# A change to a kernel

A Trainium2 kernel in raw Bass. Each change is traced through the code before it is run; then its result is given, and at the end why.

## The inputs

From the reference program:

~~~python
D_MODEL = 1024
BATCH = 1
SEQ = 1024
DEPTH = 1
CHUNK = 64
PLE_DIM = 256
EPS = 1e-6
A_HEADS = 4
A_DK = 128
A_DV = 128
A_WIDTH = A_HEADS * A_DV
B_HEADS = 8
B_HD = 64
B_WIDTH = B_HEADS * B_HD
B_LEFT_CHUNKS = 8
B_BAND = (B_LEFT_CHUNKS + 1) * CHUNK
MAX_REL = 128
N_REL = 2 * MAX_REL + 1
D_FF = ((8 * D_MODEL // 3 + 255) // 256) * 256
IN_SIZES = (A_HEADS * A_DK, A_HEADS * A_DK, A_WIDTH, A_WIDTH,
            B_WIDTH, B_WIDTH, B_WIDTH,
            D_MODEL, D_MODEL)
D_IN = sum(IN_SIZES)
DEPTH_2 = 2
N_A = max(1, DEPTH_2 // 2)
N_B = DEPTH_2 - N_A
D_RNN = 1280
RNN_BLOCKS = 10
RNN_BW = D_RNN // RNN_BLOCKS
CONV_WIDTH = 4
LRU_C = 8.0
N_HEADS = 8
QK_NOPE = 128
QK_ROPE = 64
V_DIM = 128
KV_RANK = 256
Q_RANK = 384
ROPE_THETA = 10000.0
Q_BLOCK = 128
ATTN_SCALE = (QK_NOPE + QK_ROPE) ** -0.5
_drawn_inputs = setup_inputs
def setup_inputs(seed=0):
    out = dict(first_inputs(seed))
    for name, value in second_inputs(seed + 1).items():
        if name != "x":
            out[name + "_2"] = value
    return out
def setup_inputs(seed=0):
    import zlib
    import numpy as np
    out = dict(_drawn_inputs(seed))
    spreads = {}
    factors = {'norm_mix_g': 6.799,
     'hgrn_onorm_g': 8.0,
     'attn_qnorm_g': 8.0,
     'attn_knorm_g': 8.0,
     'attn_rel_bias': 6.69,
     'norm_ffn_g': 6.873,
     'norm_ple_g': 8.0,
     'norm_a_2': 6.205,
     'b_rg_2': 8.0,
     'b_ig_2': 8.0,
     'norm_kv_2': 8.0,
     'kv_norm_2': 8.0,
     'norm_b_2': 8.0,
     'q_norm_2': 8.0,
     'final_norm_2': 2.838}
    for name, (base, spread) in spreads.items():
        noise = np.random.default_rng([zlib.crc32(name.encode()), seed]).standard_normal(out[name].shape)
        drawn = base * np.exp(spread * noise) if base else spread * noise
        out[name] = __import__('jax').numpy.asarray(drawn.astype(out[name].dtype))
    for name, factor in factors.items():
        out[name] = (out[name] * factor).astype(out[name].dtype)
    return out
~~~

## The kernel

This version passes the check below. Parts that the changes do not touch are left out, as marked.

~~~python
import numpy as np
from contextlib import ExitStack
import concourse.bass as bass
from concourse import mybir
F32 = mybir.dt.float32
F32R = mybir.dt.float32r
ACT = mybir.ActivationFunctionType
ALU = mybir.AluOpType
AX = mybir.AxisListType
P = 128
D = 1024
S = 1024
HALF = 512
EPS = 1e-6
DC = D // P
A_HEADS = 4
HEADS_B = 8
HD_B = 64
D_FF = 2816
FF_GROUPS = (8, 8, 6)
# ... lines 21 to 25 left out
LEVELS = (64, 32, 16, 8, 4, 2, 1)
NT = S // P
G_MIX, G_FFN, G_PLE, G_A, G_KV, G_B, G_FIN = 0, 8, 16, 24, 32, 40, 48
# ... lines 29 to 41 left out
STAGE = {}
_u = _t = 0
for _name, _n, _T, _C in STREAM:
    STAGE[_name] = (_u, _t, _n, _T, _C)
# ... lines 46 to 51 left out
    H, r = n // 8, n % 8
# ... lines 53 to 57 left out
CG = GH * P
# ... lines 59 to 73 left out
def source_of(u):
    for stage in ("za0", "za1"):
        u0, _, n, _, _ = STAGE[stage]
        if u0 <= u < u0 + n:
            return ZA_SOURCE[ZA_ORDER[(u - u0) // 2]] + GH * int(stage[2]) + (u - u0) % 2
    for stage in GATE_FIRST:
        u0, _, n, _, _ = STAGE[stage]
        if u0 <= u < u0 + n:
            return 12 + gate_unit(stage, u - u0)
    if FF_UNIT <= u < FF_UNIT + 2 * FF:
        return u + 8 * ff_group((u - FF_UNIT) // 2)[0]
    for g in range(3):
        u0, _, n, _, _ = STAGE[f"dn{g}"]
        if u0 <= u < u0 + n:
            return FF_UNIT + 2 * sum(FF_GROUPS[:g + 1]) + 8 * g + u - u0
    for stage, first in (("zqk", 0), ("zv", 8)):
        u0, _, n, _, _ = STAGE[stage]
        if u0 <= u < u0 + n:
            return first + u - u0
    return u
BAND_UNITS = 8
FF = D_FF // P
# ... lines 96 to 100 left out
FF_ORDER += [(n, p) for n in range(2, FF) for p in PRODUCTS]
PRODUCT_INDEX = {item: k for k, item in enumerate(FF_ORDER)}
def product_index(n, p):
    return PRODUCT_INDEX[n, p]
# ... lines 105 to 111 stand in the diff
    return 4 * ((g + s + 1) % 2) + q
def block_before(b):
    return max((e for e in range(b) if BLOCK_PLACE[e] == BLOCK_PLACE[b]), default=None)
def block_freed(b):
    e = block_before(b)
    return product_index(FF - 1, (5, 3, 6)[BLOCK_PLACE[b]]) if e is None else down_index(e // 7, e % 7, 3)
def block_is_late(b):
    e = block_before(b)
# ... lines 120 to 126 stand in the diff
    g = 0 if m < 8 else 1 if m < 16 else 2
    return g, m - 8 * g
def half_of(h):
    return slice(h * HALF, (h + 1) * HALF)
def items_of(eng, n, body, start=0):
    first = start // 2
# ... lines 133 to 146 left out
def await_at_least(eng, semaphore, count):
    if not isinstance(count, int) or count > 0:
        eng.wait_ge(semaphore, count)
def fused_kernel(nc, a):
    ctx = ExitStack()
    with ctx:
        def sem(name):
            return ctx.enter_context(nc.semaphore(name))
        BASE = (nc.sbuf_base + 31) // 32 * 32
        REG = 32768
        def at(name, shape, off, dt=F32):
            return nc.alloc_sbuf_tensor_at(name, shape, dt, offset=BASE + off)
# ... lines 159 to 164 left out
        MISC = RING + 24576
        rstd = at("rstd", [P, S], MISC)
        sq = at("squares", [P, 2, S], MISC + 4096)
        acc = at("square_sum", [P, S], MISC + 12288)
# ... lines 169 to 174 left out
        def V(c, n=1):
            return vec[:, c:c + n]
# ... lines 177 to 179 left out
        def full(name, region, dt=F32, kib=0, chunks=8):
            return at(name, [P, chunks, S], R(region, kib), dt)
        def f32(t):
            return t.bitcast(F32)
# ... lines 184 to 219 left out
        x2 = full("x_mid", 2)
# ... lines 221 to 229 left out
        gate_sq, first_copy, up_late = sq[:, 0], sq[:, 1, 0:HALF], sq[:, 1, HALF:S]
        up_early = acc[:, 0:HALF]
        act_raw = full("act_raw", 0)
        block_places = [[at(f"act_block{k}_{part}", [P, 4, HALF], R(r, kib + 8 * i), F32R) for i, part in enumerate(("high", "low"))]
                        for k, (r, kib) in enumerate(((1, 0), (1, 16), (3, 0)))]
        act_corner = at("act_corner", [P, 4, HALF], R(3, 16))
        units_early, units_late = at("down_units_early", [P, 2, 1024], R(3, 24)), at("down_units_late", [P, 4, 1024], R(4, 16))
        row_sums, row_changes = at("down_row_sums", [P, 4, HALF], R(4, 0)), at("down_row_changes", [P, 4, HALF], R(4, 8))
# ... lines 238 to 244 stand in the diff
        yH, yL = full("rnn_y_high", 2, F32R, 0, RB), full("rnn_y_low", 3, F32R, 8, RB)
        conv = at("rnn_conv", [P, S], MISC + 4096)
        convH, convL = at("rnn_conv_high", [P, S], MISC + 8192, F32R), at("rnn_conv_low", [P, S], R(4, 16), F32R)
# ... lines 248 to 250 left out
        w_riH, w_riL = [at(f"rnn_gate_weights_{n}", [P, 2 * P], R(4, k), F32R) for n, k in (("high", 30), ("low", 31))]
        x4 = full("x_late", 0)
# ... lines 253 to 285 left out
        s_h = sem("chunk_high")
        s_l = sem("chunk_low")
# ... lines 288 to 294 left out
        s_bsq, s_bsum, s_bln, s_brstd, s_bn = [sem(f"head_norm_{n}") for n in ("square", "sum", "ln", "rstd", "done")]
        s_vT, s_vt = sem("v_transposed"), sem("v_by_token")
        s_bconst, s_bias, s_biased = sem("band_constants"), sem("bias_masked"), sem("band_scores_biased")
        s_hg, s_ha, s_hp, s_hk, s_hscan = sem("hgrn_gate_silu"), sem("hgrn_softplus"), sem("hgrn_logf"), sem("hgrn_k"), sem("hgrn_scan")
        s_lD, s_lE, s_lQ, s_lS, s_lP = [sem(f"level_{n}") for n in ("difference", "decay", "qk", "scores", "placed")]
        s_hm, s_hclear = sem("level_masks_loaded"), sem("hgrn_attn_cleared")
        s_eb, s_qe, s_kb, s_ke, s_kd = [sem(f"state_{n}") for n in ("exp_b", "q", "k_difference", "exp_k", "k")]
        s_iT, s_iTe = sem("values_transposed"), sem("values_by_token")
        s_hT, s_hTe = sem("keys_transposed"), sem("keys_by_token")
        s_hU, s_hst, s_hO, s_hOe = sem("state_update"), sem("state_new"), sem("hgrn_o"), sem("hgrn_o_read")
        s_h2, s_hn, s_hrstd, s_hw = sem("o_squared"), sem("o_summed"), sem("o_rstd"), sem("o_normed")
        s_hout, s_oh, s_ol = sem("o_gated"), sem("branch_high"), sem("branch_low")
        s_gin = [sem(f"gates_in{j}") for j in range(2)]
# ... lines 308 to 314 stand in the diff
        s_wri, s_wrh, s_wrl = sem("gate_weights_loaded"), sem("gate_weights_high"), sem("gate_weights_low")
        s_ri, s_sg, s_ix, s_a, s_T, s_rs, s_rw = [sem(f"rnn_{n}") for n in ("products", "sigmoid", "ix", "a", "tanh", "sqrt", "chain")]
        s_yg, s_yh, s_yl = sem("rnn_y"), sem("rnn_y_high"), sem("rnn_y_low")
        s_xs5, s_xld5, s_cconst = sem("x_spilled_2"), sem("x_reloaded_2"), sem("mla_constants")
        s_c2, s_cs, s_crstd, s_cw, s_cwh, s_cwl = [sem(f"latent_{n}") for n in ("square", "sum", "rstd", "chain", "high", "low")]
# ... lines 320 to 322 left out
        s_krH, s_krL, s_qrH, s_qrL = [sem(f"{n}_rope_{part}") for n in "kq" for part in ("high", "low")]
        s_qnH = sem("nope_high")
        s_y7h, s_y7l = sem("mla_y_high"), sem("mla_y_low")
        class Continued:
            def __init__(self, semaphore, start):
                self.semaphore, self.start = semaphore, start
            def at(self, count):
                return self.semaphore, self.start + count
        weight_sum, weight_low = Continued(s_lD, 28), Continued(s_kb, 4)
        weight_high, copied = Continued(s_lE, 28), Continued(s_hOe, 16)
        product_done, result_read, result_scaled = Continued(s_hO, 16), Continued(s_lP, 36), Continued(s_lQ, 28)
        result_sum = Continued(s_hw, 8)
# ... lines 335 to 341 stand in the diff
        last_squares, last_sums = Continued(s_first_high, 1), Continued(s_first_low, 1)
        block = ctx.enter_context(nc.Block())
        def base(stage):
            u0, t0, n, T, C = STAGE[stage]
            return u0, t0, n * T, MM_PER_UNIT // (2 * T)
        def mm_count(stage, item, h):
            u0, _, _, inc = base(stage)
# ... lines 349 to 384 left out
        def down_unit(m):
            return w_staged[:, m] if m < 2 else units_early[:, m - 2] if m < 4 else units_late[:, m - 4]
        def down_unit_loaded(g, m):
            if m < 2:
# ... lines 389 to 395 stand in the diff
                return (row_sums if p == 5 else row_changes)[:, q, 0:width]
            first = 0 if p in (1, 7) else width
            return down_unit(q if p in (1, 2, 3) else q + 4)[:, first:first + width]
        def down_slot(g, s, q):
            place = slice(q % 2 * HALF, q % 2 * HALF + DOWN_CHUNKS[g] * P)
            return [w[:, q // 2, place] for w in (w_high, w_low)]
        def act_block(g, second, late):
            kh = DOWN_CHUNKS[g]
            return act_raw[:, second * kh:(second + 1) * kh, half_of(late)]
        def corner_block_of(g):
            return act_corner[:, 0:DOWN_CHUNKS[g]]
        def block_source(b):
            g, p = b // 7, DOWN_STEPS[b % 7]
            return corner_block_of(g) if p == 6 else act_block(g, *{1: (0, 0), 2: (1, 0), 5: (0, 0), 7: (0, 1), 3: (1, 1), 4: (1, 0)}[p])
        def block_split(b):
            return [t[:, 0:DOWN_CHUNKS[b // 7]] for t in block_places[BLOCK_PLACE[b]]]
        def block_changed(g, which):
# ... lines 413 to 420 stand in the diff
                u = 2 * i + j
                await_at_least(sp, s_split, u - 1)
                sp.dma_start(w_staged[:, j], a["weights"][bass.ds(u - shift, 1)].rearrange("u p n -> p (u n)")).then_inc(s_load[j], 16)
            def load_columns(u, unit, chunks, width, first, n, place, signal):
                j = u % 2
                src = a["weights"][unit][:, 0:chunks * width].rearrange("p (c n) -> p c n", c=chunks)[:, :, first:first + n]
                pitch = n if place is None else HALF
                start = 0 if place is None else place
                dst = w_staged[:, j, 0:chunks * pitch].rearrange("p (c n) -> p c n", c=chunks)[:, :, start:start + n]
                sp.dma_start(dst, src).then_inc(signal, 16)
            def load_mla_pair(p):
                g, k = p // 2, p % 2
                u = STAGE[f"uqr{p}"][0]
                sp.wait_ge(s_split, u - 1)
                load_columns(u, K_UNIT + 4 + 3 * g, 3, 2 * P, k * P, P, None, s_load[u % 2])
                u += 1
                sp.wait_ge(s_split, u - 1)
                sp.dma_start(w_staged[:, u % 2], a["weights"][K_UNIT + 5 + 3 * g + k]).then_inc(s_load[u % 2], 16)
                u += 1
                sp.wait_ge(s_split, u - 1)
                load_columns(u, K_UNIT + g, 2, HALF, k * 2 * P, 2 * P, 0, s_load[u % 2])
                load_columns(u, K_UNIT + 2 + g, 2, HALF, k * 2 * P, 2 * P, 2 * P, s_value_load)
            def load_unit(u):
                await_at_least(sp, s_split, u - 1)
                sp.dma_start(w_staged[:, u % 2], a["weights"][source_of(u)]).then_inc(s_load[u % 2], 16)
            def store_gates(stage, t):
                for h in range(2):
                    sp.wait_ge(s_free[bank_of(stage, t, h)], use_of(stage, 0, t) + 1)
                    sp.dma_start(a["gates"][gate_unit(stage, t)][:, half_of(h)], gate_stage(stage)[:, h]).then_inc(s_gst[h], 16)
            load_unit(0)
            for k in range(4):
                sp.dma_start(x1[:, 2 * k], a["xT"][:, 2 * k]).then_inc(s_xe[k], 16)
                sp.dma_start(x1[:, 2 * k + 1], a["xT"][:, 2 * k + 1]).then_inc(s_x[k], 16)
# ... lines 454 to 460 left out
            def load_pair(n):
                if n == 1:
                    sp.wait_ge(s_mm, MM_PER_UNIT * FF_UNIT)
                if n >= 2:
                    sp.wait_ge(*weight_low.at(product_index(n - 2, 4) + 1))
                for i in range(2):
                    u = FF_UNIT + 2 * n + i
                    if n == 0:
                        sp.wait_ge(s_split, u - 1)
                    sp.dma_start(staged(n, i), a["weights"][source_of(u)]).then_inc(pair_loaded[n % 2][i], 16)
            def store_act(m):
                sp.wait_ge(s_act, 2 * m + 2)
                sp.dma_start(act_scratch(m), tmp[:]).then_inc(act_stored.semaphore, 16)
            def load_act(m):
                g, r = ff_group(m)
                sp.wait_ge(*act_stored.at(16 * (m + 1 if g < 2 else FF)))
                if g:
                    sp.wait_ge(*block_low.at(17 + 7 * (g - 1) + (5 if r < 4 else 7)))
                else:
                    sp.wait_ge(*product_done.at(product_index(FF - 1, 1 if r < 4 else 2) + 1))
# ... lines 481 to 496 stand in the diff
                load_pair(n + 2)
                store_act(n)
            u0 = STAGE["dn0"][0]
            for m in range(2):
                load_down_unit(0, m)
# ... lines 502 to 515 stand in the diff
                load_mla_pair(p)
            items_of(sp, K_UNIT + 20, lambda i, j: load(i, j, 2), K_UNIT + 12)
            items_of(sp, LOADS, lambda i, j: load(i, j, 10), K_UNIT + 20)
            for n, h in enumerate((1, 0)):
                for first, last in ((0, 2), (2, 4), (4, 6), (6, 7), (7, 8)):
                    sp.wait_ge(s_fin, DC * n + last)
                    sp.dma_start(a["outT"][:, first:last, half_of(h)], out_sb[:, first:last, half_of(h)]).then_inc(s_out, 16)
            sp.wait_ge(s_out, 10 * 16)
        @block.gpsimd
        def _(pool):
# ... lines 526 to 532 left out
            def split_low(i, j):
                pool.wait_ge(s_wh, 2 * i + j + 1)
                nc.gpsimd.tensor_tensor(w_low[:, j], w_staged[:, j], f32(w_high[:, j]), ALU.subtract).then_inc(s_split, 1)
# ... lines 536 to 543 left out
            def level_difference(g, n):
# ... lines 545 to 549 left out
                size, part = LEVELS[n // 2], half_part(n % 2)
                b_ = hb[:, part].rearrange("p (n w) -> p n w", w=2 * size)
                nc.gpsimd.tensor_tensor(hd[:, part].rearrange("p (n w) -> p n w", w=2 * size), b_,
                                        b_[:, :, size - 1:size].broadcast_to([P, 4 * CG // (2 * size), 2 * size]), ALU.subtract).then_inc(s_lD, 1)
# ... lines 554 to 587 left out
            def weight_lowered(n, p):
                k = product_index(n, p)
                pool.wait_ge(*weight_high.at(k + 1))
                H, L = weight_slot(k)
# ... lines 592 to 600 left out
            def change_of_all(n):
                if n == 1 or n >= 3:
                    pool.wait_ge(*weight_low.at(product_index(n - 1, 6) + 1))
                weight_summed(weight_sums_of(n)[:, 1], weight_source(n, 1), weight_sums_of(n)[:, 0], ALU.subtract, 4 * n + 1)
            def changed_in_place(n):
                A11, A12, A21 = [weight_source(n, p) for p in (1, 2, 7)]
                pool.wait_ge(*weight_low.at(product_index(n, 2) + 1))
# ... lines 608 to 636 left out
                    weight_lowered(n, p)
            def down_lowered(g, s, q):
                k = down_index(g, s, q)
# ... lines 640 to 664 stand in the diff
            pool.wait_ge(s_split, FF_UNIT + 2 * FF + 24)
            u0 = STAGE["proj"][0]
            for u in (u0, u0 + 1):
                pool.wait_ge(s_load[u % 2], 16 * (u // 2 + 1 - FF // 2 - 9))
                pool.wait_ge(*product_done.at(down_index(2, 6, 1 + 2 * (u - u0)) + 1))
                nc.gpsimd.tensor_copy(w_high[:, u % 2], w_staged[:, u % 2]).then_inc(s_wh, 1)
                pool.wait_ge(s_wh, u + 1)
                nc.gpsimd.tensor_tensor(w_low[:, u % 2], w_staged[:, u % 2], f32(w_high[:, u % 2]), ALU.subtract).then_inc(s_split, 1)
# ... lines 673 to 717 left out
        def _(pe):
# ... lines 719 to 766 left out
            def low(q):
                return lambda r: (s_l, 8 * q + r + 1)
# ... lines 769 to 774 stand in the diff
            def projected(stage, t, h, first=0, last=DC):
                bank, tok, slot = projection_bank(stage, t, h), half_of(h), (STAGE[stage][0] + t) % 2
                if first == 0:
                    if h == 0:
                        pe.wait_ge(s_split, STAGE[stage][0] + t + 1)
# ... lines 780 to 1000 left out
            def product(n, p):
# ... lines 1002 to 1030 left out
            def down_product(g, s, q):
# ... lines 1032 to 1043 left out
                added = s in (2, 4, 5, 6)
# ... lines 1045 to 1114 left out
            def mla_matmuls(m, i_tile, pitch, chunks, column, high_low, h):
                bank, slot = mla_bank(m), i_tile % 2
                H, L = high_low
# ... lines 1118 to 1248 left out
        def _(act):
# ... lines 1250 to 1299 left out
            def forget_logarithm(g, k, steps=(0, 1, 2)):
                zf, zq, part = z[g]["f"], z[g]["q"], half_part(k)
# ... lines 1302 to 1343 left out
            for g in range(2):
# ... lines 1345 to 1372 left out
                for c in range(NT):
                    part = slice(c * CG, (c + 1) * CG)
# ... lines 1375 to 1469 left out
            def block_heightened(p, c, scale=1.0):
                H = blocks[p][0]
# ... lines 1472 to 1563 left out
            def block_high_of(b):
                g, s = b // 7, b % 7
                act.wait_ge(*product_done.at(block_freed(b) + 1))
                if s < 2:
                    for r in range(s * DOWN_CHUNKS[g], (s + 1) * DOWN_CHUNKS[g]):
                        act.wait_ge(*act_loaded(8 * g + r))
                elif s != 5:
                    act.wait_ge(*block_changed(g, {2: "corner", 3: "change", 4: "late", 6: "less"}[s]))
                nc.scalar.activation(block_split(b)[0], block_source(b), ACT.Copy).then_inc(block_high.semaphore, 1)
# ... lines 1573 to 1593 stand in the diff
            unit_heightened(0, 0, 1)
            block_high_of(1)
# ... lines 1596 to 1621 stand in the diff
                act.wait_ge(s_free[bank_of("pleg", j, 1)], use_of("pleg", i, j) + 1)
                nc.scalar.activation(tmp[:], tmp[:], ACT.Sigmoid).then_inc(s_sig, 1)
                act.wait_ge(s_pz, m + 1)
                await_at_least(act, s_l, m + (8 * 3 - 1))
                nc.scalar.activation(sq[:, j], chunk_of(x2, m), ACT.Square)
                nc.scalar.activation(chunk_of(h4H, m), chunk_of(x2, m), ACT.Copy, scale=vec[:, bass.ds(m + G_A, 1)]).then_inc(s_h, 1)
                act.dma_start(chunk_of(a["x_spill_rnn"], m), chunk_of(x2, m)).then_inc(s_xs3, 16)
# ... lines 1629 to 1633 left out
            def y_high(n):
                act.wait_ge(s_yg, n + 1)
                nc.scalar.activation(chunk_of(yH, n), chunk_of(rgate, n), ACT.Copy).then_inc(s_yh, 1)
            def rnn_decay(n):
# ... lines 1638 to 1643 left out
                nc.scalar.activation(chunk_of(xb, n), r_buf[:], ACT.Exp, scale=derived_of(1)).then_inc(s_a, 1)
                act.wait_ge(s_a, n + 1)
                nc.scalar.activation(r_buf[:], r_buf[:], ACT.Tanh, scale=derived_of(11)).then_inc(s_T, 1)
# ... lines 1647 to 1652 left out
            def rnn_block(n):
# ... lines 1654 to 1656 left out
                nc.scalar.activation(w_riH[:], w_ri[:, n] if static else w_ri[:, bass.ds(n, 1)], ACT.Copy).then_inc(s_wrh, 1)
# ... lines 1658 to 1734 left out
            def mla_normed(n):
                q, nk = n % 4, mla.items[n][2]
                act.wait_ge(mla.inverted, n + 1)
                nc.scalar.activation(mla.probs[:, n % 2, 0:nk * P], mla.probs[:, n % 2, 0:nk * P], ACT.Copy,
                                     scale=stat[:, 12 + q:13 + q]).then_inc(s_normed, 1)
# ... lines 1740 to 1781 left out
        def _(dve):
            def low_of(L, source, H):
                return nc.vector.tensor_tensor(L, source, f32(H), ALU.subtract)
# ... lines 1785 to 1858 left out
            def log_forget(g, k):
                zf, zi, zq, part = z[g]["f"], z[g]["i"], z[g]["q"], half_part(k)
# ... lines 1861 to 1863 left out
            def log_key(g, k):
                zf, zi, zq, part = z[g]["f"], z[g]["i"], z[g]["q"], half_part(k)
# ... lines 1866 to 1923 left out
            def place(g, m):
                size = LEVELS[m // 2]
                late = lambda t: t.rearrange("p g (n two s) -> p g n two s", two=2, s=size)[:, :, :, 1]
# ... lines 1927 to 1955 left out
            def o_gated(g, q):
                part = slice(q * 2 * CG, (q + 1) * 2 * CG)
# ... lines 1958 to 2115 left out
            def scaled_difference(out, x, scale, subtracted):
                return nc.vector.scalar_tensor_tensor(out=out, in0=x, scalar=scale, in1=subtracted, op0=ALU.mult, op1=ALU.subtract)
            def raw(p, c):
                return raw_blocks[p][:, c]
            def block_lowered(p, c, scale=1.0):
                H, L = blocks[p]
# ... lines 2122 to 2134 left out
            for m in range(DC):
                c, early, late = m % 4, half_of(0), half_of(1)
# ... lines 2137 to 2148 left out
                else:
                    scaled_difference(blocks[2][1][:, c], x2[:, m, early], gain(m), f32(blocks[2][0][:, c]))
                    second = scaled_difference(blocks[3][1][:, c], x2[:, m, late], gain(m), f32(blocks[3][0][:, c]))
# ... lines 2152 to 2165 left out
            def result(n, p, out, other):
                dve.wait_ge(*product_done.at(product_index(n, p) + 1))
                nc.vector.tensor_tensor(out, ps[:, product_bank(n, p)], other, ALU.add).then_inc(result_read.semaphore, 1)
                dve.wait_ge(*result_read.at(5 * n + {2: 1, 3: 2, 6: 3, 7: 4, 4: 5}[p]))
            def summed(out, first, second):
                nc.vector.tensor_tensor(out, first, second, ALU.add).then_inc(result_sum.semaphore, 1)
# ... lines 2172 to 2195 left out
            def ff_pair_early(n):
                gate_early = gate_sq[:, half_of(0)]
                result(n, 4, up_early, first_copy)
# ... lines 2199 to 2228 stand in the diff
                dve.wait_ge(*product_done.at(down_index(g, s, q) + 1))
# ... lines 2230 to 2249 stand in the diff
                result(0, 2, gate_early, first_copy)
                for c in range(4):
                    block_lowered(4, c)
# ... lines 2253 to 2267 left out
                dve.wait_ge(*weight_low.at(product_index(1, 6) + 1))
# ... lines 2269 to 2295 left out
                nc.vector.tensor_tensor(tmp[:, half_of(0)], gate_early, up_early, ALU.mult).then_inc(s_act, 1)
            first_pair()
            for n in range(1, FF - 1):
# ... lines 2299 to 2315 stand in the diff
                        dve.wait_ge(s_ph, c + 1)
# ... lines 2317 to 2334 stand in the diff
                for h in range(2):
                    read("pleg", i, j, h, lambda p: nc.vector.tensor_tensor(tmp[:, half_of(h)], p, rstd[:, half_of(h)], ALU.mult))
                dve.wait_ge(s_sig, m + 1)
                nc.vector.tensor_tensor(tmp[:], tmp[:], chunk_of(proj, m), ALU.mult).then_inc(s_pc, 1)
                dve.wait_ge(s_pc, m + 1)
                nc.vector.tensor_tensor(chunk_of(x2, m), chunk_of(x2, m), tmp[:], ALU.add).then_inc(s_pz, 1)
            split_x(3, x2, h4H, h4L, G_A, ple_add)
# ... lines 2342 to 2347 left out
            def recurrence(n, between=None):
                dve.wait_ge(s_rs, n + 1)
                nc.vector.scalar_tensor_tensor(out=r_buf[:], in0=chunk_of(xb, n), scalar=1.0, in1=r_buf[:],
                                               op0=ALU.add, op1=ALU.mult).then_inc(s_rw, 1)
# ... lines 2352 to 2356 left out
                nc.vector.tensor_tensor_scan(out=r_buf[:], data0=xb[:].rearrange("p c t -> p (c t)")[:, bass.ds(n * S, S)], data1=i_buf[:], initial=0.0,
                                             op0=ALU.mult, op1=ALU.add).then_inc(s_rw, 1)
# ... lines 2359 to 2361 left out
            def y_low(n):
                dve.wait_ge(s_yh, n + 1)
                low_of(chunk_of(yL, n), chunk_of(rgate, n), chunk_of(yH, n)).then_inc(s_yl, 1)
# ... lines 2365 to 2464 left out
            def mla_read(m):
# ... lines 2466 to 2479 left out
                elif i in (2, 4, 12, 13, 6, 7, 14, 15):
                    h = {2: 0, 4: 1, 12: 0, 13: 1, 6: 0, 7: 1, 14: 0, 15: 1}[i]
                    H, L = (q_nopeH, q_nopeL) if i in (2, 4, 12, 13) else (k_nopeH, k_nopeL)
# ... lines 2483 to 2674 left out
~~~

## The check

Each version is built for the chip and then run in the instruction-level simulator with its race detector on. The run must end, and the outputs must be finite and agree with the reference within bounds. A version can fail by a data race, a semaphore race, a deadlock, NaN or inf, wrong values, a read of memory that it has not written, or a refusal by the build. The simulator fills memory that was never written with NaN and refuses most reads of bytes that still belong to an earlier tile.

## Change 1, to the kernel above

~~~diff
--- before.py
+++ after.py
@@ -105,7 +105,7 @@
 DOWN_STEPS = (1, 2, 6, 5, 7, 3, 4)
 DOWN_CHUNKS = (4, 4, 3)
 BLOCKS = 7 * len(DOWN_CHUNKS)
-BLOCK_PLACE = (0, 1, 2, 0, 1, 2, 0, 2, 0, 1, 2, 0, 1, 2, 1, 2, 0, 1, 2, 0, 1)
+BLOCK_PLACE = (0, 1, 2) * 6 + (0, 1, 0)
 def down_index(g, s, q):
     return 7 * FF + 28 * g + 4 * s + q
 def down_bank(g, s, q):
@@ -120,7 +120,7 @@
     return e is not None and e == b - 2
 def down_target(s, q):
     return {0: (q, 0), 1: (q, 0), 2: (q, 1), 3: (q + 4, 1), 4: (q + 4, 1), 5: (q, 1), 6: (q + 4, 0)}[s]
-HALVES_READY = (1, 4, 5, 6)
+EARLY_LOWS = 2
 def product_bank(n, p):
     return PRODUCT_BANKS[product_index(n, p) % 6]
 def ff_group(m):
@@ -238,7 +238,7 @@
         h2H, h2L = full("h_ple_high", 3, F32R), full("h_ple_low", 4, F32R)
         proj = full("ple_proj", 0)
         p_in = full("p_in", 0, F32, 0, 2)
-        pH, pL = full("p_high", 0, F32R, 24, 2), full("p_low", 1, F32R, 0, 2)
+        pH, pL = full("p_high", 0, F32R, 24, 2), full("p_low", 1, F32R, 16, 2)
         h4H, h4L = full("h_rnn_high", 0, F32R), full("h_rnn_low", 1, F32R)
         xb = full("rnn_in", 2, F32, 0, RB)
         rgate = full("rnn_gate", 3, F32, 8, RB)
@@ -308,7 +308,7 @@
         s_mg, s_mgh, s_mgl = sem("merged"), sem("merged_high"), sem("merged_low")
         s_x2 = sem("x_mid_loaded_then_p")
         s_silu, s_act = sem("silu"), sem("act")
-        s_psq, s_psum = sem("ple_half_squared"), sem("ple_half_summed")
+        s_psq, s_psum = sem("ple_squared"), sem("ple_summed")
         s_ph, s_pl, s_sig, s_pc, s_pz = [sem(f"ple_{n}") for n in ("high", "low", "sigmoid", "product", "added")]
         s_xs3 = sem("x_spilled")
         s_rg, s_cv, s_ch, s_cl = sem("rnn_gate_silu"), sem("conv_chain"), sem("conv_high"), sem("conv_low")
@@ -335,7 +335,7 @@
         act_stored, pair_loaded = Continued(s_hm, 16), [s_load, s_gin]
         block_raw, block_high, block_low, corner_term = Continued(s_hst, 14), Continued(s_h2, 16), Continued(s_hout, 8), Continued(s_iTe, 8)
         output_read = Continued(s_l, 52)
-        row_sum, units_loaded = Continued(s_hw, 8 + 3 * FF), [Continued(t, 8) for t in (s_vT, s_vt, s_hT, s_hTe)]
+        row_sent, late_loaded, negated = [Continued(t, 8) for t in (s_vT, s_vt, s_hT, s_hTe)], Continued(s_bias, 2 * HEADS_B), Continued(s_hw, 8 + 3 * FF)
         squares_lowered, latent_added = Continued(s_ha, 12), Continued(s_hscan, 2)
         s_out, s_fin = sem("out_stored"), sem("out_ready")
         s_first_high, s_first_low = sem("first_half_high"), sem("first_half_low")
@@ -389,7 +389,18 @@
                 return s_load[m], 8 * FF_UNIT + 16 * (FF // 2 + g + 1)
             if m < 4:
                 return s_gin[m - 2], 64 + 16 * (FF // 2 + g + 1)
-            return units_loaded[m - 4].at(16 * (g + 1))
+            return late_loaded.at(64 * (g + 1))
+        def row_stage(g, q, name):
+            return row_sent[q].at(80 * g + 16 * (1 + ("base", "sum", "change", "late", "first").index(name)))
+        def negated_at(g, kind, q):
+            return negated.at(12 * g + 4 * ("change", "late", "first").index(kind) + q + 1)
+        def down_columns(g, m, second):
+            width = DOWN_CHUNKS[g] * P
+            return slice(second * width, (second + 1) * width)
+        def down_source(g, m, second):
+            return a["weights"][source_of(STAGE["dn0"][0] + 8 * g + m)][:, down_columns(g, m, second)]
+        def down_sign(s):
+            return -1.0 if s in (2, 5) else 1.0
         def down_weights(g, s, q):
             width, p = DOWN_CHUNKS[g] * P, DOWN_STEPS[s]
             if p in (5, 6):
@@ -413,8 +424,6 @@
             return block_raw.at(20 + 4 * g + {"change": 1, "corner": 2, "late": 3, "less": 4}[which])
         def down_read(g, s, q):
             return result_read.at(5 * FF + 28 * g + 4 * s + q + 1)
-        def half_place(i):
-            return sq[:, i // 2 % 2, half_of(i % 2)]
         @block.sync
         def _(sp):
             def load(i, j, shift=0):
@@ -481,16 +490,29 @@
                 sp.dma_start(act_raw[:, r], act_scratch(m)).then_inc(act_loaded(m)[0], 16)
             def load_down_unit(g, m):
                 if g:
-                    sp.wait_ge(*weight_low.at(down_index(g - 1, 5 if m < 4 else 6, m % 4) + 1))
+                    sp.wait_ge(*weight_low.at(down_index(g - 1, 5, m) + 1))
                 elif m < 2:
                     sp.wait_ge(*weight_low.at(product_index(FF - 2, 4) + 1))
-                elif m < 4:
+                else:
                     sp.wait_ge(*product_done.at(product_index(FF - 1, 7) + 1))
-                else:
+                u = STAGE["dn0"][0] + 8 * g + m
+                sp.dma_start(down_unit(m), a["weights"][source_of(u)]).then_inc(down_unit_loaded(g, m)[0], 16)
+            def load_late_weights(g):
+                if not g:
                     sp.wait_ge(*weight_low.at(product_index(FF - 1, 4) + 1))
                     sp.wait_ge(*product_done.at(product_index(FF - 1, 5) + 1))
-                u = STAGE["dn0"][0] + 8 * g + m
-                sp.dma_start(down_unit(m), a["weights"][source_of(u)]).then_inc(down_unit_loaded(g, m)[0], 16)
+                for q in range(4):
+                    if g:
+                        sp.wait_ge(*weight_low.at(down_index(g - 1, 6, q) + 1))
+                    sp.dma_start(down_weights(g, 6, q), down_source(g, 4 + q, 1)).then_inc(late_loaded.semaphore, 16)
+            def load_row_base(g):
+                for q in range(4):
+                    if g:
+                        sp.wait_ge(*weight_low.at(down_index(g - 1, 3, q) + 1))
+                        sp.wait_ge(*row_stage(g - 1, q, "first"))
+                    else:
+                        sp.wait_ge(*product_done.at(7 * FF))
+                    sp.dma_start(down_weights(g, 3, q), down_source(g, 4 + q, 0)).then_inc(row_sent[q].semaphore, 16)
             load_pair(0)
             load_pair(1)
             for n in range(FF - 2):
@@ -502,14 +524,20 @@
             for m in range(8):
                 load_act(m)
             store_act(FF - 2)
-            for m in range(2, 8):
+            for m in range(2, 4):
                 load_down_unit(0, m)
             store_act(FF - 1)
+            load_row_base(0)
+            load_late_weights(0)
             for g in range(1, 3):
-                for r in range(FF_GROUPS[g]):
+                load_row_base(g)
+                for r in range(DOWN_CHUNKS[g - 1]):
                     load_act(8 * g + r)
-                for m in range(8):
+                for m in range(4):
                     load_down_unit(g, m)
+                for r in range(DOWN_CHUNKS[g - 1], FF_GROUPS[g]):
+                    load_act(8 * g + r)
+                load_late_weights(g)
             sp.wait_ge(*weight_low.at(down_index(2, 5, 1) + 1))
             items_of(sp, K_UNIT, load, u0 + 24)
             for p in range(4):
@@ -640,25 +668,37 @@
                 pool.wait_ge(*weight_high.at(k + 1))
                 H, L = down_slot(g, s, q)
                 nc.gpsimd.tensor_tensor(L, down_weights(g, s, q), f32(H), ALU.subtract).then_inc(weight_low.semaphore, 1)
+            def row_added(out, source, q):
+                nc.gpsimd.dma_start(out, source, accum_op=ALU.add).then_inc(row_sent[q].semaphore, 16)
+            def rows_summed(g, q):
+                pool.wait_ge(*row_stage(g, q, "base"))
+                row_added(down_weights(g, 3, q), down_source(g, 4 + q, 1), q)
             def row_changed(g, q):
-                pool.wait_ge(*row_sum.at(4 * g + q + 1))
-                nc.gpsimd.tensor_tensor(down_weights(g, 2, q), down_weights(g, 0, q), down_weights(g, 3, q), ALU.subtract).then_inc(weight_sum.semaphore, 1)
+                pool.wait_ge(*negated_at(g, "change", q))
+                pool.wait_ge(*row_stage(g, q, "sum"))
+                row_added(down_weights(g, 2, q), down_weights(g, 3, q), q)
             def second_row_changed(g, q):
-                nc.gpsimd.tensor_tensor(down_weights(g, 4, q), down_weights(g, 4, q), down_weights(g, 0, q), ALU.subtract).then_inc(weight_sum.semaphore, 1)
+                pool.wait_ge(*negated_at(g, "late", q))
+                pool.wait_ge(*row_stage(g, q, "change"))
+                row_added(down_weights(g, 4, q), down_source(g, 4 + q, 0), q)
             def first_row_changed(g, q):
-                pool.wait_ge(*weight_low.at(down_index(g, 1, q) + 1))
-                pool.wait_ge(*weight_sum.at(4 * FF + 12 * g + q + 1))
-                nc.gpsimd.tensor_tensor(down_weights(g, 5, q), down_weights(g, 5, q), down_weights(g, 2, q), ALU.add).then_inc(weight_sum.semaphore, 1)
+                pool.wait_ge(*negated_at(g, "first", q))
+                pool.wait_ge(*row_stage(g, q, "late"))
+                row_added(down_weights(g, 5, q), down_weights(g, 2, q), q)
+            for q in range(4):
+                down_lowered(0, 0, q)
             for g in range(3):
-                for s in range(7):
+                for q in range(4):
+                    rows_summed(g, q)
+                if g == 0:
                     for q in range(4):
-                        down_lowered(g, s, q)
-                        if s == 1:
-                            row_changed(g, q)
-                        if s == 2:
-                            second_row_changed(g, q)
-                        if s == 3:
-                            first_row_changed(g, q)
+                        down_lowered(0, 1, q)
+                for q in range(4):
+                    row_changed(g, q)
+                for q in range(4):
+                    second_row_changed(g, q)
+                for q in range(4):
+                    first_row_changed(g, q)
             nc.gpsimd.tensor_tensor(derived[0:1, 72:73], V(V_ONE)[0:1], V(V_ONE)[0:1], ALU.add).then_inc(s_wh, 2 * FF + 24)
             pool.wait_ge(s_wh, FF_UNIT + 2 * FF + 24)
             nc.gpsimd.tensor_tensor(derived[0:1, 72:73], V(V_ONE)[0:1], V(V_ONE)[0:1], ALU.add).then_inc(s_split, 2 * FF + 24)
@@ -769,6 +809,8 @@
             def norm(n, q):
                 def hook():
                     pe.wait_ge(*((s_sum0, 8) if n == 0 else (s_l, 8 * q + 8)))
+                    if n == 2:
+                        pe.wait_ge(s_psum, DC)
                     for h in range(2):
                         nc.tensor.matmul(ps[:, 4 + h], ones[:], acc[:, half_of(h)], start=True, stop=True).then_inc(s_nsum, 1)
                 return hook
@@ -1573,21 +1615,35 @@
             def unit_heightened(g, s, q):
                 k = down_index(g, s, q)
                 act.wait_ge(*product_done.at(k - 3))
-                if s in (0, 6):
-                    act.wait_ge(*down_unit_loaded(g, q if s == 0 else q + 4))
-                elif s == 3:
-                    act.wait_ge(*row_sum.at(4 * g + q + 1))
+                if s == 0:
+                    act.wait_ge(*down_unit_loaded(g, q))
+                elif s == 6:
+                    act.wait_ge(*down_unit_loaded(g, q + 4))
                 elif s != 1:
-                    act.wait_ge(*weight_sum.at(4 * FF + 12 * g + {2: 0, 4: 4, 5: 8}[s] + q + 1))
-                nc.scalar.activation(down_slot(g, s, q)[0], down_weights(g, s, q), ACT.Copy).then_inc(weight_high.semaphore, 1)
-            def half_squared(s, q):
-                i = 4 * HALVES_READY.index(s) + q
-                m, late = down_target(s, q)
+                    act.wait_ge(*row_stage(g, q, {2: "change", 3: "sum", 4: "late", 5: "first"}[s]))
+                nc.scalar.activation(down_slot(g, s, q)[0], down_weights(g, s, q), ACT.Copy, scale=down_sign(s)).then_inc(weight_high.semaphore, 1)
+            def change_negated(g, q):
+                act.wait_ge(*down_unit_loaded(g, q))
+                if g:
+                    act.wait_ge(*weight_low.at(down_index(g - 1, 2, q) + 1))
+                    act.wait_ge(*row_stage(g - 1, q, "first"))
+                else:
+                    act.wait_ge(*product_done.at(7 * FF))
+                nc.scalar.activation(down_weights(g, 2, q), down_weights(g, 0, q), ACT.Copy, scale=-1.0).then_inc(negated.semaphore, 1)
+            def late_negated(g, q):
+                if g:
+                    act.wait_ge(*weight_low.at(down_index(g - 1, 4, q) + 1))
+                else:
+                    act.wait_ge(*weight_low.at(product_index(FF - 1, 4) + 1))
+                    act.wait_ge(*product_done.at(product_index(FF - 1, 5) + 1))
+                nc.scalar.activation(down_weights(g, 4, q), down_weights(g, 0, q), ACT.Copy, scale=-1.0).then_inc(negated.semaphore, 1)
+            def first_negated(g, q):
+                act.wait_ge(*weight_low.at(down_index(g, 1, q) + 1))
+                nc.scalar.activation(down_weights(g, 1, q), down_weights(g, 1, q), ACT.Copy, scale=-1.0).then_inc(negated.semaphore, 1)
+            def last_high(s, q):
+                m = down_target(s, q)[0]
                 act.wait_ge(*down_read(2, s, q))
-                await_at_least(act, s_psum, i - 3)
-                nc.scalar.activation(half_place(i), x2[:, m, half_of(late)], ACT.Square).then_inc(s_psq, 1)
-                if s >= 5:
-                    nc.scalar.activation(h2H[:, m], x2[:, m], ACT.Copy, scale=V(G_PLE + m)).then_inc(s_h, 1)
+                nc.scalar.activation(h2H[:, m], x2[:, m], ACT.Copy, scale=V(G_PLE + m)).then_inc(s_h, 1)
             block_high_of(0)
             gate_silu(n, 0)
             unit_heightened(0, 0, 0)
@@ -1596,26 +1652,40 @@
             gate_silu(n, 1)
             unit_heightened(0, 0, 2)
             unit_heightened(0, 0, 3)
+            for q in range(4):
+                change_negated(0, q)
+            for q in range(4):
+                late_negated(0, q)
             for t in range(BLOCKS):
-                s, squares = t % 7, t >= BLOCKS - 7 and t % 7 in HALVES_READY
-                if t + 2 < BLOCKS and not block_is_late(t + 2):
-                    block_high_of(t + 2)
-                if t == BLOCKS - 2:
+                g, s = t // 7, t % 7
+                if t == BLOCKS - 3:
                     act.wait_ge(*block_low.at(17 + BLOCKS - 2))
                     act.dma_start(p_in[:], a["pT"]).then_inc(s_x2, 16)
                 if t == BLOCKS - 1:
                     act.wait_ge(s_x2, 32)
                     for c in range(2):
                         nc.scalar.activation(pH[:, c], p_in[:, c], ACT.Copy).then_inc(s_ph, 1)
+                if t + 2 < BLOCKS and not block_is_late(t + 2):
+                    block_high_of(t + 2)
                 for q in range(4):
                     if t + 1 < BLOCKS:
                         unit_heightened((t + 1) // 7, (t + 1) % 7, q)
-                    if squares and q:
-                        half_squared(s, q - 1)
-                if squares:
-                    half_squared(s, 3)
+                    if s == 1:
+                        first_negated(g, q)
+                    if s == 6 and g < 2:
+                        change_negated(g + 1, q)
+                    if g == 2 and s >= 5 and q:
+                        last_high(s, q - 1)
+                if s == 6 and g < 2:
+                    for q in range(4):
+                        late_negated(g + 1, q)
+                if g == 2 and s >= 5:
+                    last_high(s, 3)
                 if t + 2 < BLOCKS and block_is_late(t + 2):
                     block_high_of(t + 2)
+            for m in range(DC):
+                await_at_least(act, s_psum, m - 1)
+                nc.scalar.activation(sq[:, m % 2], x2[:, m], ACT.Square).then_inc(s_psq, 1)
             norm_rstd(2)
             def ple(i, j):
                 m = 2 * i + j
@@ -2199,30 +2269,45 @@
                 rescaled(up_early, 0).then_inc(result_sum.semaphore, 1)
                 dve.wait_ge(*result_sum.at(3 * n + 3))
                 nc.vector.tensor_tensor(tmp[:, half_of(0)], gate_early, up_early, ALU.mult).then_inc(s_act, 1)
-            def block_low_of(b):
-                dve.wait_ge(*block_high.at(16 + b + 1))
-                H, L = block_split(b)
-                low_of(L, block_source(b), H).then_inc(block_low.semaphore, 1)
-            def blocks_changed(b):
-                g, s = b // 7, b % 7
-                if s == 0:
-                    nc.vector.tensor_tensor(act_block(g, 0, 0), act_block(g, 0, 1), act_block(g, 0, 0), ALU.subtract).then_inc(block_raw.semaphore, 1)
-                elif s == 1:
+            def block_low_of(b, second=None):
+                (H, L), source = block_split(b), block_source(b)
+                if second is None:
+                    dve.wait_ge(*block_high.at(16 + b + 1))
+                    low_of(L, source, H).then_inc(block_low.semaphore, 1)
+                    return
+                part = slice(2, None) if second else slice(0, 2)
+                if not second:
+                    dve.wait_ge(*block_high.at(16 + b + 1))
+                low = low_of(L[:, part], source[:, part], H[:, part])
+                if second:
+                    low.then_inc(block_low.semaphore, 1)
+            def block_changed_to(g, which):
+                if which == "change":
+                    out, first, second, operation = act_block(g, 0, 0), act_block(g, 0, 1), act_block(g, 0, 0), ALU.subtract
+                elif which == "corner":
                     dve.wait_ge(*block_changed(g, "change"))
                     if g == 0:
                         dve.wait_ge(*product_done.at(product_index(FF - 1, 7) + 1))
-                    nc.vector.tensor_tensor(corner_block_of(g), act_block(g, 0, 0), act_block(g, 1, 1), ALU.subtract).then_inc(block_raw.semaphore, 1)
-                    nc.vector.tensor_tensor(act_block(g, 0, 1), act_block(g, 0, 1), act_block(g, 1, 1), ALU.subtract).then_inc(block_raw.semaphore, 1)
-                elif s == 2:
+                    out, first, second, operation = corner_block_of(g), act_block(g, 0, 0), act_block(g, 1, 1), ALU.subtract
+                elif which == "late":
+                    out, first, second, operation = act_block(g, 0, 1), act_block(g, 0, 1), act_block(g, 1, 1), ALU.subtract
+                else:
                     dve.wait_ge(*block_changed(g, "corner"))
-                    nc.vector.tensor_tensor(act_block(g, 1, 0), act_block(g, 1, 0), corner_block_of(g), ALU.add).then_inc(block_raw.semaphore, 1)
-            def rows_summed(g, q):
-                if g:
-                    dve.wait_ge(*weight_low.at(down_index(g - 1, 3, q) + 1))
+                    out, first, second, operation = act_block(g, 1, 0), act_block(g, 1, 0), corner_block_of(g), ALU.add
+                nc.vector.tensor_tensor(out, first, second, operation).then_inc(block_raw.semaphore, 1)
+            def down_lowered(g, s, q):
+                H, L = down_slot(g, s, q)
+                dve.wait_ge(*weight_high.at(down_index(g, s, q) + 1))
+                if down_sign(s) < 0:
+                    low = scaled_difference(L, down_weights(g, s, q), -1.0, f32(H))
                 else:
-                    dve.wait_ge(*product_done.at(7 * FF))
-                dve.wait_ge(*down_unit_loaded(g, q + 4))
-                nc.vector.tensor_tensor(down_weights(g, 3, q), down_weights(g, 4, q), down_weights(g, 6, q), ALU.add).then_inc(row_sum.semaphore, 1)
+                    low = low_of(L, down_weights(g, s, q), H)
+                low.then_inc(weight_low.semaphore, 1)
+            def last_low(s, q):
+                m = down_target(s, q)[0]
+                dve.wait_ge(s_h, 16 + m + 1)
+                nc.vector.scalar_tensor_tensor(out=h2L[:, m], in0=x2[:, m], scalar=V(G_PLE + m), in1=f32(h2H[:, m]),
+                                               op0=ALU.mult, op1=ALU.subtract).then_inc(s_l, 1)
             def down_added(g, s, q):
                 m, late = down_target(s, q)
                 x = x2[:, m, half_of(late)]
@@ -2230,20 +2315,6 @@
                 if s in (1, 4):
                     dve.wait_ge(*down_read(g, s - 1, q))
                 nc.vector.tensor_tensor(x, ps[:, down_bank(g, s, q)], x, ALU.add).then_inc(result_read.semaphore, 1)
-            def half_summed(s, q):
-                i = 4 * HALVES_READY.index(s) + q
-                m, late = down_target(s, q)
-                total = acc[:, half_of(late)]
-                dve.wait_ge(s_psq, i + 1)
-                if i in (0, 4):
-                    nc.vector.tensor_copy(total, half_place(i)).then_inc(s_psum, 1)
-                else:
-                    dve.wait_ge(s_psum, i)
-                    nc.vector.tensor_tensor(total, total, half_place(i), ALU.add).then_inc(s_psum, 1)
-                if s >= 5:
-                    dve.wait_ge(s_h, 16 + m + 1)
-                    nc.vector.scalar_tensor_tensor(out=h2L[:, m], in0=x2[:, m], scalar=V(G_PLE + m), in1=f32(h2H[:, m]),
-                                                   op0=ALU.mult, op1=ALU.subtract).then_inc(s_l, 1)
             def first_pair():
                 gate_early, gate_late = gate_sq[:, half_of(0)], gate_sq[:, half_of(1)]
                 dve.wait_ge(*copied.at(1))
@@ -2299,17 +2370,12 @@
                 ff_pair(n)
                 ff_pair_early(n)
             last_pair(FF - 1)
-            blocks_changed(0)
             block_low_of(1)
-            blocks_changed(1)
+            block_changed_to(0, "change")
+            block_changed_to(0, "corner")
+            dve.wait_ge(*weight_low.at(down_index(0, EARLY_LOWS, 0)))
             for t in range(BLOCKS):
                 g, s = t // 7, t % 7
-                if s == 0:
-                    for q in range(4):
-                        rows_summed(g, q)
-                if t + 2 < BLOCKS and not block_is_late(t + 2):
-                    block_low_of(t + 2)
-                    blocks_changed(t + 2)
                 if t == BLOCKS - 1:
                     dve.wait_ge(*product_done.at(down_index(2, 5, 3) + 1))
                     for c in range(2):
@@ -2317,18 +2383,36 @@
                         low_of(pL[:, c], p_in[:, c], pH[:, c]).then_inc(s_pl, 1)
                 for q in range(4):
                     down_added(g, s, q)
-                    if g == 2 and s in HALVES_READY and q:
-                        half_summed(s, q - 1)
-                if g == 2 and s in HALVES_READY:
-                    half_summed(s, 3)
+                    if EARLY_LOWS <= t + 1 < BLOCKS:
+                        down_lowered((t + 1) // 7, (t + 1) % 7, q)
+                    if g == 2 and s >= 5 and q:
+                        last_low(s, q - 1)
+                    if t and s == 0 and q == 0:
+                        block_changed_to(g, "corner")
+                    if q in (1, 2) and t + 2 < BLOCKS and not block_is_late(t + 2):
+                        block_low_of(t + 2, q - 1)
+                    if q == 3:
+                        if s == 1:
+                            block_changed_to(g, "late")
+                        elif s == 2:
+                            block_changed_to(g, "less")
+                        elif s == 6 and g < 2:
+                            block_changed_to(g + 1, "change")
+                if g == 2 and s >= 5:
+                    last_low(s, 3)
                 if t + 2 < BLOCKS and block_is_late(t + 2):
                     block_low_of(t + 2)
-                    blocks_changed(t + 2)
             for t in range(DC):
                 if t == 6:
                     dve.wait_ge(s_mm, mm_count("proj", 7, 1))
                 for h in range(2):
                     read("proj", t // 2, t % 2, h, lambda p: nc.vector.tensor_copy(proj[:, t, half_of(h)], p))
+                dve.wait_ge(s_psq, t + 1)
+                if t == 0:
+                    nc.vector.tensor_copy(acc[:], sq[:, 0]).then_inc(s_psum, 1)
+                else:
+                    dve.wait_ge(s_psum, t)
+                    nc.vector.tensor_tensor(acc[:], acc[:], sq[:, t % 2], ALU.add).then_inc(s_psum, 1)
             norm_rstd(2)
             def ple_add(i, j):
                 m = 2 * i + j
~~~

### Trace

1. Hunks in order.
 - `BLOCK_PLACE` becomes `(0,1,2)*6 + (0,1,0)`. `HALVES_READY` goes and `EARLY_LOWS = 2` comes.
 - `pL` moves from region 1 KiB 0 to KiB 16.
 - `s_psq` and `s_psum` are renamed.
 - `row_sum` and `units_loaded` become `row_sent[4]`, `late_loaded` and `negated`.
 - New helpers: `row_stage`, `negated_at`, `down_columns`, `down_source`, `down_sign`.
 - SP: units 4 to 7 arrive as half loads (`load_late_weights`), and `load_row_base` fills `row_sums`.
 - Pool: row sums become accumulating DMAs, and only 8 lows stay there.
 - PE: norm 2 waits `s_psum` for DC.
 - ACT: negated copies, a signed high copy, `last_high`, and squares moved after the loop.
 - DVE: takes the lows from step 2 on, splits `block_low_of` in two, and spreads `block_changed_to` over q.
 - DVE: the square sum joins the `proj` reads.

2. Places. The pattern gives 21 entries. For b from 3 to 19, `block_before(b)` is b-3, so `e == b - 2` is false and the block is not late. For b = 20 the place is 0, last held by 18, so it is late and waits for `down_index(2, 4, 3)`. `pL` at region 1 KiB 16 to 24 is the high part of place 1, last used by block 19. DVE writes it after `product_done.at(down_index(2, 5, 3) + 1)`, which is block 19's last product. Closed.

3. `p_in` covers `act_raw` chunks 0 and 1. Group 2 has kh = 3, so block 20 reads chunks 3 to 5, and `pH` at KiB 24 covers chunks 6 and 7. The wait `block_low.at(17 + BLOCKS - 2)` moved one trip earlier. `load_act` uses 17+5 and 17+7 for five and seven finished blocks, so this count means 19 blocks, 0 to 18. Block 18 is the last reader of the first three chunks. Closed.

4. Row DMAs. `row_sent[q]` goes base 16, sum 32, change 48, late 64, first 80 per group. Each stage waits for the previous one's full count: `rows_summed` on "base", `row_changed` on "sum", `second_row_changed` on "change", `first_row_changed` on "late". The next base waits on "first". One DMA per semaphore is in flight, as the Trainium skill's DMA page asks. The accumulate is issued from GpSimd, the only engine that page allows for it. ACT writes the destinations of `row_changed`, `second_row_changed` and `first_row_changed` first, guarded by `negated_at`. ACT's order is four change, four late, four first, matching 12g + 4·kind + q + 1. Closed.

5. `late_loaded` takes four DMAs to 64 per group and is waited only at 64(g+1). The next group's loads wait for `weight_low` of step 6, which follows ACT's wait on the full 64. Closed.

6. Signed weights. (s=2) holds first row minus sum and is scaled by -1. (s=5) holds -B plus `row_changes`, also scaled by -1. (s=4) is C minus A. These match the old formulas: sum minus A, C minus A, and B plus (sum minus A). Closed for values.

7. First trips of the three loops, group 0.
 - DVE before the loop does low 1, "change", "corner", then waits for 8 Pool lows.
 - ACT t=0 runs `block_high_of(2)`, which waits on "corner" of group 0. That was incremented before DVE's loop, so it passes. ACT then heightens units of step 1, and Pool lowers them.
 - DVE t=1 lowers step 2. ACT t=1 heightens it after `row_stage` "change".
 - DVE t=1, q=3 makes "late". ACT t=2 needs it for block 4; DVE's t=1 needed nothing from ACT past its t=1. "less" comes at DVE t=2 and is needed at ACT t=4. No cycle.

8. Trips 5 and 6. ACT t=5 does high of block 7 and DVE t=5 its low. SP loads group 1's first chunks after five block lows and units 0 to 3 after the step-5 lows, made at DVE t=4. ACT t=6 does high of block 8, then units of step 7. DVE t=6 lowers step 7, does low of block 8 at q=1 and 2, and at q=3 makes "change" of group 1. That takes `block_raw` to 20+4+1 = 25 in the numbering of `block_changed`.

9. Trip 7: who makes "corner" of group 1, and what stands before it? ACT t=7 starts with `if t + 2 < BLOCKS and not block_is_late(t + 2): block_high_of(t + 2)`. Block 9 has place 0, previous user 6, so it is not late. There s = 9 % 7 = 2, so ACT executes `act.wait_ge(*block_changed(g, {2: "corner", ...}[s]))`, which is `block_raw` at 26. Only after that does ACT's `for q` loop run `unit_heightened(1, 1, q)`.

10. DVE t=7 is g=1, s=0. For q=0 it runs `down_added(1, 0, 0)`, which block 7 and step-7 weights let through. Next, `EARLY_LOWS <= t + 1 < BLOCKS` is 2 <= 8 < 21, so it runs `down_lowered(1, 1, 0)`, whose first wait is `weight_high.at(down_index(1, 1, 0) + 1)`. With `down_index(1, 1, 0)` = 7FF + 28 + 4, the wait needs 7FF + 33. Only later in the same q does `if t and s == 0 and q == 0: block_changed_to(g, "corner")` stand.

11. Could the high count reach 7FF + 33 otherwise? `unit_heightened` increments once per unit in order; ACT's trip 6 ends with (1, 0, 3), count 7FF + 32. The next increment is in ACT's trip 7, behind the wait for 26. Could `block_raw` reach 26 otherwise? Four changes belong to each group: group 0 ends at 24 and "change" of group 1 is 25. The sixth is the "corner" DVE has not reached. Each engine block is one in-order stream, so neither wait can be passed over.

12. Does the earlier code differ? It did `blocks_changed(t + 2)` for b = 8 during t=6, so "corner" of group 1 came before t=7, and DVE had no weight lows to make. The cycle comes from the new placement together with the new `down_lowered` on DVE.

13. Remaining places. The post-loop squares alternate `sq[:, m % 2]` with `await_at_least(act, s_psum, m - 1)`, which frees the slot two back. The sums wait for `s_psq` t+1 and `s_psum` t, and PE waits for 8 sums. These close, though the run does not get there. In-place `first_negated` waits for `weight_low` of step 1, after ACT's own high copy. Closed.

14. Weighing. Nothing before trip 7 shows an unordered access or an illegal operand in the printed lines. ACT waits for DVE's "corner" of group 1, and DVE waits for ACT's first weight high of step 8. This is met on every schedule, so the forecast is a hang at the start of group 1 of the down projection.

Verdict before the run: it deadlocks (chance of passing: 3 in 100).

### Result

The version failed with a semaphore race.

~~~text
SemaphoreRace: Activation (I-15572) increments semaphore 170:o_normed from 74 to 75 and is not ordered after DVE (I-19132)'s wait for it >= 73, which can be met by DVE (I-19130) (incremented it to 73) and also by this update: on hardware the wait may pass after either.
~~~

## Trying a fix

Semaphore 170, `o_normed`, is `s_hw`. With FF = 22, `result_sum` starts at 8 and takes 3 * 22 increments on DVE, ending at 74. `negated` continues it from 8 + 66 = 74. Change 1 replaced DVE's own `row_sum` there with ACT's copies. The first `change_negated(0, 0)` makes 74 into 75, yet waits only for the unit and `product_done.at(7 * FF)`, which PE supplies; nothing orders it after DVE's increment to 73 or DVE's wait for it. It needs ACT to wait for the complete `result_sum`. All negated copies follow that first one, so one place serves. Steps 9 to 11 hold separately: for groups 1 and 2 "corner" stands behind a low that needs ACT past that corner, so it must come before `down_lowered`.

~~~diff
--- before.py
+++ after.py
@@ -1630,4 +1630,5 @@
                 else:
                     act.wait_ge(*product_done.at(7 * FF))
+                    act.wait_ge(*result_sum.at(3 * FF))
                 nc.scalar.activation(down_weights(g, 2, q), down_weights(g, 0, q), ACT.Copy, scale=-1.0).then_inc(negated.semaphore, 1)
             def late_negated(g, q):
@@ -2384,10 +2385,10 @@
                 for q in range(4):
                     down_added(g, s, q)
+                    if t and s == 0 and q == 0:
+                        block_changed_to(g, "corner")
                     if EARLY_LOWS <= t + 1 < BLOCKS:
                         down_lowered((t + 1) // 7, (t + 1) % 7, q)
                     if g == 2 and s >= 5 and q:
                         last_low(s, q - 1)
-                    if t and s == 0 and q == 0:
-                        block_changed_to(g, "corner")
                     if q in (1, 2) and t + 2 < BLOCKS and not block_is_late(t + 2):
                         block_low_of(t + 2, q - 1)
~~~

Waiting for 74 places ACT's increment after every DVE increment that the old waits count. It adds no cycle: ACT's next trip needs the group 0 "corner", which DVE makes after `last_pair`. With "corner" ahead of `down_lowered`, ACT passes blocks 9 and 16 and supplies the highs. The main risk is a fault hidden so far, likely around norm 2, whose PE wait for eight sums depends on the left-out place of its hook, or in the accumulating DMAs. Chance of passing: 70 in 100.

The patched version stopped with an error in the simulator.

~~~text
RuntimeError: Attempt to update semaphore #137 v_transposed in software dma but it must start at 0 and instead its value is 24
~~~

### A second try, on top of the first

The race report no longer appears; this stop does not prove the first patch, nor does it reach group 1. The fault it shows is another, which step 4 passed as closed. Semaphore 137, `v_transposed`, is `s_vT`, carried by `row_sent[0]`. It stands at 8 from earlier work, and SP's base load adds 16, giving 24. Then `rows_summed(0, 0)` issues the first accumulating DMA from GpSimd on it. The Trainium skill's DMA page asks for a dedicated semaphore that is 0 at its first DMA use. `row_sent[1]` to `row_sent[3]` have the same slip. The software DMAs need a fresh semaphore without SP's base loads. One suffices, and spares the likely scarce supply: four DMAs per stage, waited only at full multiples of 64.

~~~diff
--- before.py
+++ after.py
@@ -339,4 +339,5 @@
         squares_lowered, latent_added = Continued(s_ha, 12), Continued(s_hscan, 2)
         s_out, s_fin = sem("out_stored"), sem("out_ready")
+        s_rows = sem("down_rows_added")
         s_first_high, s_first_low = sem("first_half_high"), sem("first_half_low")
         last_squares, last_sums = Continued(s_first_high, 1), Continued(s_first_low, 1)
@@ -392,5 +393,7 @@
             return late_loaded.at(64 * (g + 1))
         def row_stage(g, q, name):
-            return row_sent[q].at(80 * g + 16 * (1 + ("base", "sum", "change", "late", "first").index(name)))
+            if name == "base":
+                return row_sent[q].at(16 * (g + 1))
+            return s_rows, 256 * g + 64 * (1 + ("sum", "change", "late", "first").index(name))
         def negated_at(g, kind, q):
             return negated.at(12 * g + 4 * ("change", "late", "first").index(kind) + q + 1)
@@ -670,5 +673,5 @@
                 nc.gpsimd.tensor_tensor(L, down_weights(g, s, q), f32(H), ALU.subtract).then_inc(weight_low.semaphore, 1)
             def row_added(out, source, q):
-                nc.gpsimd.dma_start(out, source, accum_op=ALU.add).then_inc(row_sent[q].semaphore, 16)
+                nc.gpsimd.dma_start(out, source, accum_op=ALU.add).then_inc(s_rows, 16)
             def rows_summed(g, q):
                 pool.wait_ge(*row_stage(g, q, "base"))
~~~

`s_rows` is 0 at its first use and only GpSimd's DMAs raise it. Each stage waits for the previous stage's full 64, and the next group's sums follow base loads that waited for all of "first", so no increment is unordered against a wait. The waits become coarser without a cycle. Remaining risks are the total of semaphores, which left-out lines hide, the place of the norm 2 hook, and faults past the stop. Chance of passing: 66 in 100.

The patched version passed the check.

The run confirms that the three mends together pass the check; the patched version was not run on a chip. The race and the refused semaphore are cured. Moving "corner" was not tested alone. The price of one `s_rows` is overlap: each stage now waits for all four q of the stage before, where `row_sent[q]` tied only its own q. That semaphores are scarce was a guess at left-out lines.

## Why change 1 failed

For a wait for at least a count, an increment that the wait did not count but by which it can also be met has to be ordered after the wait, or after the increments that it counted. Before the change `row_sum` continued the same semaphore, but DVE itself incremented it, after its own waits. A chip could be harmed if the wait for 73, which stands in left-out lines, guards a result that DVE wrote itself, as the printed wait at `3 * n + 3` does: the Trainium skill's VectorE page says DVE's drain does not make a same-engine read after write safe. Such an early pass was not run.

The second fault has its own rule, which the simulator's message gives: a software DMA may update a semaphore only if that semaphore was 0 at the first such use. Before the change `units_loaded` continued the same four semaphores at 8, but SP issued its DMAs, and the row sums were DVE instructions. A continued count that the check accepts for SP's loads is thus refused for accumulating DMAs from GpSimd.

The trace in hindsight. Step 4 went wrong twice. It checked `negated` only by order, "matching 12g + 4·kind + q + 1. Closed", and passed over the base on which that count starts. It never asked who else increments or waits on `s_hw`. `result_sum = Continued(s_hw, 8)`, `dve.wait_ge(*result_sum.at(3 * n + 3))` and the two waits of `change_negated(0, q)` were printed, and the removed `rows_summed` showed that the incrementing engine moved from DVE to ACT. It also took one DMA in flight per semaphore as enough for `row_sent`, although `Continued(t, 8)` showed that those semaphores do not start at 0.

Step 14's claim that nothing unordered precedes trip 7 is false: the racing increment is ACT's first for group 0 and stands before trip 0. The refused update is the first accumulating DMA of group 0, also ahead of trip 7.

Step 6 reaches a true result from false wording. (s=2) holds the sum minus A, since `change_negated` writes -A and `row_changed` adds the sum. The old formulas were A minus sum and B plus (A minus sum); the scale of -1 on both copies gives those values.

The cycle of steps 9 to 11 does follow from the printed code. No run reached it: the race stopped the run of change 1, and both patched versions already have "corner" before `down_lowered` at q == 0.

To carry over. When a change moves the increments of a continued semaphore to another engine, list every earlier wait on that same physical semaphore and find what orders the new engine's first increment after each of them, or after the increments that it counts, as the wait for 74 does here; a gapless count is not enough. When the new increments come from software DMAs, check also that the semaphore is 0 at their first use.
